# A change to a kernel

A Trainium2 kernel in Tile. Each change is traced through the code before it is run; then its result is given, and at the end why.

## The inputs

From the reference program:

~~~python
D_MODEL = 1024
BATCH = 1
SEQ = 256
DEPTH = 2
D_MIX = D_MODEL
S5_WIDTH = D_MIX // 2
S5_GROUP_CH = 16
S5_GROUPS = S5_WIDTH // S5_GROUP_CH
S5_STATE = 64
S5_CHUNK = 128
GLA_WIDTH = D_MIX - S5_WIDTH
GLA_HEADS = 4
GLA_DK = GLA_WIDTH // 2
GLA_HEAD_K = GLA_DK // GLA_HEADS
GLA_HEAD_V = GLA_WIDTH // GLA_HEADS
GLA_GATE_RANK = 16
GLA_GATE_TAU = 16.0
GLA_CHUNK = 64
IN_SPLITS = (S5_WIDTH, S5_WIDTH + GLA_DK, S5_WIDTH + 2 * GLA_DK, S5_WIDTH + 2 * GLA_DK + GLA_WIDTH, S5_WIDTH + 2 * GLA_DK + 2 * GLA_WIDTH)
IN_COLS = S5_WIDTH + 2 * GLA_DK + 2 * GLA_WIDTH + GLA_GATE_RANK
D_FF = 7 * D_MODEL // 2
N_EXPERTS = 8
TOP_K = 2
N_DENSE = (DEPTH + 1) // 2
N_MOE = DEPTH // 2
DN_ALPHA = (2.0 * DEPTH) ** 0.25
DN_BETA = (8.0 * DEPTH) ** -0.25
N_MOD = 6
MOD_STD = 0.1
LN_EPS = 1e-5
RMS_EPS = 1e-6
kernel_name = 'hymba_s5_gla_deepnorm_moe_trunk'
~~~

The reference program's inputs, by name, type and shape:

~~~text
x: float32 [1, 256, 1024]
c: float32 [1, 1024]
mod_w: float32 [2, 1024, 6144]
mod_b: float32 [2, 6144]
w_in: float32 [2, 1024, 2064]
w_out: float32 [2, 1024, 1024]
s5_lam_re: float32 [2, 32, 64]
s5_lam_im: float32 [2, 32, 64]
s5_log_dt: float32 [2, 32]
s5_b_re: float32 [2, 32, 64, 16]
s5_b_im: float32 [2, 32, 64, 16]
s5_c_re: float32 [2, 32, 16, 64]
s5_c_im: float32 [2, 32, 16, 64]
s5_d: float32 [2, 512]
s5_w_glu: float32 [2, 512, 512]
s5_b_glu: float32 [2, 512]
gla_w_alpha_up: float32 [2, 16, 256]
gla_b_alpha: float32 [2, 256]
gla_head_gain: float32 [2, 512]
ln_mix_g: float32 [2, 1024]
ln_mix_b: float32 [2, 1024]
ffn_w_gate: float32 [1, 1024, 3584]
ffn_w_up: float32 [1, 1024, 3584]
ffn_w_down: float32 [1, 3584, 1024]
moe_w_router: float32 [1, 1024, 8]
moe_b_router: float32 [1, 8]
moe_w_gate: float32 [1, 8, 1024, 3584]
moe_w_up: float32 [1, 8, 1024, 3584]
moe_w_down: float32 [1, 8, 3584, 1024]
ln_ffn_g: float32 [2, 1024]
ln_ffn_b: float32 [2, 1024]
~~~

## The kernel

This version passes the check below. Parts that the changes do not touch are left out, as marked.

~~~python
import itertools
import math
from contextlib import ExitStack
import numpy as np
import concourse.bass as bass
import concourse.tile as tile
from concourse import mybir
from concourse._compat import with_exitstack
F32 = mybir.dt.float32
F32R = mybir.dt.float32r
I32 = mybir.dt.int32
AF = mybir.ActivationFunctionType
ALU = mybir.AluOpType
AX = mybir.AxisListType
PSUM = bass.MemoryType.PSUM
P = 128
T = 256
D = 1024
DFF = 3584
NE = 8
ALPHA = 4.0 ** 0.25
LN_EPS = 1e-5
RMS_EPS = 1e-6
NG = 3
NS = 32 * NG
STAGES = ((0, 2048), (2048, 1536))
RING = 12288, 12288, 7168
LVL = (16, 8, 4, 2, 1, 0)
MAGIC = 1.5 * 2.0 ** 23
# ... lines 30 to 53 left out
ORDER = "gsvgsgnsgsfggggYgg", "gsvgsgnfsgsggggYgg"
class Halves(list):
    def __getitem__(self, i):
        if not isinstance(i, tuple):
            return list.__getitem__(self, i)
        s = i[1]
        o = s.start // 1024
        return list.__getitem__(self, o)[:, s.start - 1024 * o:s.stop - 1024 * o]
class Trunk:
    def __init__(self, ctx, tc, a):
        self.tc, self.nc, self.a = tc, tc.nc, a
        nc = tc.nc
        self.cst = ctx.enter_context(tc.tile_pool(name="cst", bufs=1))
        self.nraw = 0
        self.after, self.nlast, self.once, self.sub = None, {}, [], None
        self.pst = ctx.enter_context(ExitStack())
        self.psum = self.pst.enter_context(tc.tile_pool(name="psum", bufs=2, space=PSUM))
        self.banks = dict(s=2, g=2, w=2, m=2)
        cc = self.cst.tile([P, 848], F32, name="cc")
        nc.sync.dma_start(cc, a["cst"])
        self.cc = cc
        self.ident = cc[:, 0:128]
        self.tri = cc[:, 128:256]
        self.iota = cc[:, 256:384]
        self.reset = cc[:, 384:640]
        self.lmask = cc[:, 640:832].rearrange("p (l i) -> p l i", l=6)
        self.rev8 = cc[:, 832:840]
        self.sel8 = cc[:, 840:848]
        self.ones = self.cst.tile([P, P], F32, name="ones")
        nc.vector.memset(self.ones, 1.0)
        self.cols = {}
        self.gt = {}
    def bank(self, role):
        role = role if role in self.banks else "s"
        return self.psum.tile([P, 512], F32, name="bk" + role, tag="bk" + role, bufs=self.banks[role])
    def banks_for_experts(self):
        self.pst.close()
        self.psum = self.pst.enter_context(self.tc.tile_pool(name="psum2", bufs=3, space=PSUM, reuse_waits="tile"))
        self.banks = dict(s=3, g=3, w=2)
    def slot(self):
        if self.nraw == len(self.rings) and self.once:
            return self.once.pop()
        pool = self.rings[self.nraw % len(self.rings)]
        self.nraw += 1
        if isinstance(pool, str):
            return self.tab.tile([P, 2048], F32, name="raw", tag=pool)
        if pool is self.x:
            return pool.rearrange("p t d -> p (t d)")
        return pool.tile([P, 2048], F32, name="raw", tag="raw")
    def raw(self, src):
        t = self.slot()
        with ExitStack() as st:
            if self.after:
                st.enter_context(self.tc.issue_after(self.after))
            n = src.shape[1]
            if isinstance(t, Halves):
                for h in range(2):
                    self.nc.sync.dma_start(list(t)[h].rearrange("p (a b) -> p a b", a=n // 2), src[:, n // 2 * h:n // 2 * h + n // 2, :])
            else:
                self.last = self.nc.sync.dma_start(t.rearrange("p (a b) -> p a b", a=n), src).ins
        return t
    def colunit(self, w, kh, c0, n=512):
        return w[512 * kh:512 * kh + 512, c0:c0 + n].rearrange("(k p) c -> p k c", p=P)
    def rowunit(self, w, r0):
        return w[r0:r0 + 256, :].rearrange("(k p) c -> p k c", p=P)
    def split(self, src, hi, lo, sub=None):
        nc = self.nc
        nc.scalar.activation(hi, src, AF.Copy)
        (sub or nc.vector).tensor_tensor(lo, src, hi.bitcast(F32), op=ALU.subtract)
    def hilo(self, src, behind=()):
        r = self.raw(src)
        wh, wl = Halves(), Halves()
        with ExitStack() as st:
            for ins in behind:
                st.enter_context(self.tc.issue_after(ins))
            for h in range(2):
                wh.append(self.hlp.tile([P, 1024], F32R, name="wh", tag="wh", bufs=4))
                wl.append(self.hlp.tile([P, 1024], F32R, name="wl", tag="wl", bufs=4))
                self.split(r[:, 1024 * h:1024 * h + 1024], wh[h], wl[h])
        return wh, wl
    def load_cols(self, l):
        nc, a = self.nc, self.a
        rows = self.tp.tile([P, P], F32, name=f"rows{l}", tag="rows")
        col = self.cst.tile([P, 98], F32, name=f"col{l}")
# ... lines 138 to 145 left out
        ps = self.bank("m")
# ... lines 147 to 149 left out
    def init_mod(self):
        nc = self.nc
        cr = self.tp.tile([8, P], F32, name="c_rows")
        nc.sync.dma_start(cr, self.a["c"][0].rearrange("(r c) -> r c", c=P))
        yield
        ps = self.bank("m")
        nc.tensor.transpose(ps[:, 0:8], cr, self.ident[0:8, 0:8])
        ca = self.cst.tile([P, 8], F32, name="c_act")
        nc.scalar.activation(ca, ps[:, 0:8], AF.Silu)
        cz = self.cst.tile([P, 8, 32], F32, name="c_pad")
# ... lines 160 to 162 left out
        self.modc = {l: self.cst.tile([P, 4, 8], F32, name=f"modc{l}") for l in (0, 1)}
        yield
    def mod_units(self, l, which):
        return (self.raw(self.colunit(self.a["mod_w"][l], n % 2, 512 * (2 * which + n // 2))) for n in range(4))
    def mod_pe(self, l, chunk, row, units):
        nc = self.nc
        ps = self.bank("m")
        for kh in range(2):
            u = units.pop(0) if units else self.raw(self.colunit(self.a["mod_w"][l], kh, 512 * chunk))
            for q in range(4):
                nc.tensor.matmul(ps[32 * q:32 * q + 32, :], self.c_pad[:, 4 * kh + q, :], u[:, 512 * q:512 * q + 512],
                                 start=(kh == 0), stop=(kh == 1), skip_group_check=True, tile_position=(0, 32 * q))
        nc.scalar.activation(row, ps, AF.Copy)
    def mod_dve(self, l, chunk, row, kh):
        nc = self.nc
        u = self.raw(self.colunit(self.a["mod_w"][l], kh, 512 * chunk))
        for q in range(4):
            k = 4 * kh + q
            src = u[:, 512 * q:512 * q + 512]
            if k == 0:
                nc.vector.tensor_scalar(row, src, self.c_act[:, 0:1], None, op0=ALU.mult)
            else:
                nc.vector.scalar_tensor_tensor(row, src, self.c_act[:, k:k + 1], row, op0=ALU.mult, op1=ALU.add)
    def mod(self, l, which, on_pe, units=None):
        nc = self.nc
        gate = which in (2, 5)
        rows = [self.modp.tile([P, 512], F32, name="mrow", tag="mrow", bufs=2) for _ in range(2)]
# ... lines 190 to 197 left out
        if gate:
            g = self.gt[l, which] = self.gtp.tile([P, D], F32, name=f"gt{l}{which}", tag="gt")
# ... lines 200 to 218 left out
    def vexp(self, x, n, m1, tag):
        nc = self.nc
        V = lambda nm: self.tp.tile([P, n], F32, name=f"ve_{nm}{tag}")
# ... lines 222 to 231 left out
        e2 = self.tp.tile([P, n], I32, name=f"ve_e2{tag}")
# ... lines 233 to 242 left out
    def cmul(self, ore, oim, ar, ai, br, bi, t, eng=None):
        e = eng or self.nc.vector
        e.tensor_tensor(t[0], ar, br, op=ALU.mult)
        e.tensor_tensor(t[1], ai, bi, op=ALU.mult)
        e.tensor_tensor(t[2], ar, bi, op=ALU.mult)
        e.tensor_tensor(t[3], ai, br, op=ALU.mult)
        e.tensor_tensor(ore, t[0], t[1], op=ALU.subtract)
        e.tensor_tensor(oim, t[2], t[3], op=ALU.add)
    def s5_load(self, l):
        nc, a, tp = self.nc, self.a, self.tp
        q = nc.scalar if l == 0 else nc.gpsimd
        rows = tp.tile([64, P], F32, name="s5rows")
# ... lines 255 to 258 left out
        ld = tp.tile([48, 2], F32, name="s5ld")
# ... lines 260 to 263 left out
        crow = tp.tile([P, 2, 4, 64], F32, name="s5crow", tag="s5crow")
# ... lines 265 to 267 left out
    def s5_tables(self, l):
        nc, a, tp = self.nc, self.a, self.tp
        V = nc.vector
# ... lines 271 to 273 left out
        ps = self.bank("m")
        nc.tensor.transpose(ps[:, 0:64], rows, self.ident[0:64, 0:64])
        par = tp.tile([P, 4, 16], F32, name="s5par")
# ... lines 277 to 281 left out
        bm = tp.tile([P, 2, 16, 16], F32, name="s5bm", tag="s5bm")
        nc.scalar.activation(bm, pb.rearrange("p (h a j) -> p a j h", h=16, a=2), AF.Copy)
        yield
        cm = tp.tile([P, 2, 16, 16], F32, name="s5cm")
# ... lines 286 to 291 left out
        N16 = lambda nm: tp.tile([P, 16], F32, name="s5_" + nm)
        dt, _ = self.vexp(par[:, 2, :], 16, False, "d")
        yield
        aa, th = N16("a"), N16("th")
        V.tensor_tensor(aa, lre, dt, op=ALU.mult)
        V.tensor_tensor(th, lim, dt, op=ALU.mult)
# ... lines 298 to 310 left out
        un = tp.tile([P, 2, 16], F32, name="s5un")
        pw = tp.tile([P, 2, 4, 16], F32, name="s5pw")
# ... lines 313 to 318 left out
        V.tensor_tensor(mr, mr, cm1, op=ALU.add)
        mi = pw[:, 1, 0, :]
        V.tensor_tensor(den, lre, lre, op=ALU.mult)
        V.tensor_tensor(t0, lim, lim, op=ALU.mult)
        V.tensor_tensor(den, den, t0, op=ALU.add)
        V.reciprocal(rd, den)
        V.tensor_tensor(t0, mr, lre, op=ALU.mult)
        V.tensor_tensor(t1, mi, lim, op=ALU.mult)
        V.tensor_tensor(wr, t0, t1, op=ALU.add)
        V.tensor_tensor(wr, wr, rd, op=ALU.mult)
        V.tensor_tensor(t0, mi, lre, op=ALU.mult)
        V.tensor_tensor(t1, mr, lim, op=ALU.mult)
        V.tensor_tensor(wi, t0, t1, op=ALU.subtract)
        V.tensor_tensor(wi, wi, rd, op=ALU.mult)
        yield
        s4 = tp.tile([P, 4, 2, 16], F32, name="s5s4")
# ... lines 335 to 339 left out
        sc = [tp.tile([P, 16, 16], F32, name=f"s5sc{k}") for k in range(4)]
        bb = tp.tile([P, 2, 16, 16], F32, name="s5bb")
# ... lines 342 to 344 left out
        bst = [self.tab.tile([P, 8, 2, P], F32, name=f"s5bst{n}") for n in range(2)]
        cp = self.tab.tile([P, 2, 16, 4, 32], F32, name="s5cp")
        c0 = tp.tile([P, 2, 16, 32], F32, name="s5c0", tag="s5bm")
        G = nc.gpsimd
        bps = [tp.tile([P, 8, 4, 32], F32, name=f"s5bp{n}") for n in range(2)]
# ... lines 350 to 353 left out
        gc = [tp.tile([P, 16, 16], F32, name=f"s5gc{k}") for k in range(4)]
# ... lines 355 to 358 left out
        nci = tp.tile([P, 16, 16], F32, name="s5nci")
# ... lines 360 to 372 left out
        tri = self.tab.tile([P, 16, 4, 32], F32, name="s5tri")
# ... lines 374 to 407 left out
        e2, e4 = [tp.tile([P, 2, 16], F32, name=f"s5e{n}") for n in (2, 4)]
# ... lines 409 to 413 left out
        rot = self.tab.tile([P, 2, 16, 64], F32, name="s5rot")
# ... lines 415 to 417 left out
        e_4 = self.sm.tile([P, 16], F32, name="s5dec", tag="s5dec", bufs=1)
        V.tensor_tensor(e_2, ea, ea, op=ALU.mult)
        V.tensor_tensor(flat(e_4), perm(e_2), perm(e_2), op=ALU.mult)
        yield
        n = 1
        step = e4
        while n < 64:
# ... lines 425 to 434 left out
            if n < 64:
                nx = tp.tile([P, 2, 16], F32, name=f"s5st{n}")
# ... lines 437 to 447 left out
        dg = tp.tile([P, 16, 32], F32, name="s5dg", tag="s5crow")
# ... lines 449 to 454 left out
    def s5_state(self, l, uS):
        nc, wk, V = self.nc, self.wk, self.nc.vector
        t = self.s5
        xr = wk.tile([P, 16, 64], F32, name="s5xr")
        xi = wk.tile([P, 16, 64], F32, name="s5xi")
# ... lines 460 to 462 left out
        for g in range(4):
# ... lines 464 to 470 left out
            sn_ = wk.tile([P, 512], F32, name="s5sn", tag=("glkq", "s5sn")[g // 2], bufs=2)
# ... lines 472 to 474 left out
        for g in range(4):
# ... lines 476 to 484 left out
            z = wk.tile(B4, F32, name="s5z", tag="s5z", bufs=1)
# ... lines 486 to 488 left out
            dq = wk.tile([P, 2, 4, 64], F32, name="s5dq", tag="s5dq", bufs=1)
# ... lines 490 to 500 left out
    def s5_out(self, l, uS, xr, xi):
        nc, wk, V = self.nc, self.wk, self.nc.vector
        t = self.s5
        yg = wk.tile([P, 4, T], F32, name="s5yg")
# ... lines 505 to 531 left out
        for i in range(4):
            sg = wk.tile([P, T], F32, name="s5sg", tag=("s5z", "s5dq")[i % 2], bufs=1)
# ... lines 534 to 537 left out
    def gla_run(self, l, q8, kT, aT, vn, gps):
        nc, wk, V = self.nc, self.wk, self.nc.vector
        wa = wk.tile([16, 256], F32, name="wa")
        nc.gpsimd.dma_start(wa, self.a["gla_w_alpha_up"][l])
        ps = self.bank("g")
# ... lines 543 to 545 left out
        S = lambda nm, tag=None, bufs=None: wk.tile([P, 512], F32, name=nm, tag=tag or nm, **({"bufs": bufs} if bufs else {}))
# ... lines 547 to 553 left out
        V.tensor_tensor(mn, mn, ab, op=ALU.subtract)
# ... lines 555 to 561 left out
        V.tensor_tensor(eq, eq, qf, op=ALU.mult)
        dk = S("gldk", tag="glab")
        b64 = b.rearrange("p (c t) -> p c t", t=64)
        el = wk.tile([P, 8], F32, name="glel")
# ... lines 566 to 568 left out
        V.tensor_tensor(dk, dk, kf, op=ALU.mult)
# ... lines 570 to 585 left out
        def block32(pb, n, kk, qq):
            for bk in range(8):
                tt, b4 = bk // 4, bk % 4
                for h in range(4):
                    pr, pa = h // 2, h % 2
                    r = slice(64 * pa, 64 * pa + 64)
                    o = 128 * (n % 3) + 64 * pr + 32 * tt
                    nc.tensor.matmul(pb[pa][32 * b4:32 * b4 + 32, o:o + 32], kk[r, pr, 32 * bk:32 * bk + 32],
                                     qq[r, pr, 32 * bk:32 * bk + 32], start=True, stop=True,
                                     tile_position=(64 * pa, 32 * b4))
        rds = []
        for g in range(2):
            pb = [self.bank("g") for _ in range(2)]
            if g == 1:
# ... lines 600 to 604 left out
                kn = wk.tile([P, 2, 256], F32, name="glkn", tag="wa")
                nc.scalar.activation(kn, pk.rearrange("p (t k) -> p t k", t=2), AF.Copy)
                st = wk.tile([P, 3, 2, P], F32, name="glst")
# ... lines 608 to 636 left out
            for n in range(3 * g, 3 * g + 3):
                kk, qq = level(LVL[n])
                block32(pb, n, kk, qq)
                if n == 5:
                    A = [wk.tile([P, 4, P], F32, name=f"glA{tt}", tag="s5sn", bufs=2) for tt in range(2)]
# ... lines 642 to 644 left out
                if n == 3 * g + 2:
                    for pa in range(2):
                        tm = wk.tile([P, 3, 4, 32], F32, name="gltm", bufs=1)
                        V.tensor_tensor(tm, pb[pa][:, 0:384].rearrange("p (l x i) -> p l x i", l=3, x=4),
                                        self.lmask[:, 3 * g:3 * g + 3, None, :].to_broadcast([P, 3, 4, 32]), op=ALU.mult)
                        rd = wk.tile([P, 2, 2, 32], F32, name=f"glrd{pa}{g}")
# ... lines 651 to 678 left out
        ms = wk.tile([P, 8], F32, name="glms", tag="glms")
# ... lines 680 to 713 left out
    def rsqrt(self, V, x, n, tag):
        y, t, p = [self.sm.tile([P, n], F32, name=f"rq_{k}{tag}", tag=f"rq_{k}{tag}", bufs=1) for k in "ytp"]
        pool = V is self.nc.gpsimd
        self.nc.vector.tensor_scalar(y.bitcast(I32), x.bitcast(I32), -0.5, float(0x5f3759df), op0=ALU.mult, op1=ALU.add)
        V.tensor_tensor(t, y, y, op=ALU.mult)
        V.tensor_tensor(t, t, x, op=ALU.mult)
        V.tensor_scalar(p, t, 0.375, -1.25, op0=ALU.mult, op1=ALU.add)
        V.tensor_tensor(p, p, t, op=ALU.mult)
# ... lines 722 to 726 left out
        V.tensor_tensor(t, y, y, op=ALU.mult)
# ... lines 728 to 735 left out
    def mixer(self, l, fill=()):
        nc, V, wk, a = self.nc, self.nc.vector, self.wka, self.a
# ... lines 738 to 756 left out
        uS = wk.tile([P, 16, 64], F32, name="uS")
        uv = uS.rearrange("p (i q) c -> p i q c", q=4)
        def ustack(c, ps):
            if c % 2 == 0:
                return
            both = ubank[c // 2].rearrange("p (c t) -> p c t", c=2)
            for s in range(4):
                for q in range(4):
                    r = slice(32 * (3 - s), 32 * (3 - s) + 32)
                    dst, src = uv[r, c - 1:c + 1, q, :], both[32 * q:32 * q + 32, :, s::4]
                    if c == 1:
                        nc.scalar.activation(dst, src, AF.Copy)
                    else:
                        V.tensor_copy(dst, src)
        q8 = wk.tile([P, 2, T], F32, name="q8")
        kT = wk.tile([P, 2, T], F32, name="kT")
# ... lines 773 to 785 left out
        def qk(c, ps):
            if c < 2:
                nc.scalar.activation(q8[:, c, :], ps, AF.Copy, scale=0.125)
            else:
                nc.scalar.activation(kT[:, c - 2, :], ps, AF.Copy)
        wa = wk.tile([P, 8, 16], F32, name="wlow")
        nc.sync.dma_start(wa, w[:, 2048:2064].rearrange("(k p) c -> p k c", p=P))
        wah, wal = [wk.tile([P, 128], F32R, name=f"wlow{n}") for n in "hl"]
# ... lines 794 to 800 left out
        aT = wk.tile([16, T], F32, name="aT")
        vn = wk.tile([P, 2, 512], F32, name="vn")
        gps = wk.tile([P, 2, 512], F32, name="gn")
# ... lines 804 to 826 left out
        ys = [[self.bank("ws"[tt]) for _ in range(2)] for tt in range(2)]
        def products(tt, u, k2, wh, wl, first, last):
            k, xs = 2 * u + k2, slice(128 * tt, 128 * tt + 128)
            for n, (mm, ww) in enumerate(((self.hh, wh), (self.hh, wl), (self.hl, wh))):
                for h in range(2):
                    c = slice(1024 * k2 + 512 * h, 1024 * k2 + 512 * h + 512)
                    nc.tensor.matmul(ys[tt][h], mm[:, k, xs], ww[:, c], start=(first and n == 0), stop=(last and n == 2))
# ... lines 834 to 838 left out
        ws = [self.hilo(self.rowunit(a["w_out"][l], 256 * u)) for u in (2, 3)]
# ... lines 840 to 844 left out
    def warm(self, x, n=1):
        if n:
            ps = self.bank("m")
            for _ in range(n):
                self.nc.tensor.matmul(ps[0:x.shape[1], :], x, self.cc[:, 0:512], start=True, stop=True)
    def norm_rows(self, l, gname, bname):
        g = self.lnp.tile([P, D], F32, name="lng", tag="yp")
        b = self.lnp.tile([P, D], F32, name="lnb", tag="yhl")
        self.nc.sync.dma_start(g, self.a[gname][l:l + 1, :].to_broadcast([P, D]))
        self.nc.sync.dma_start(b, self.a[bname][l:l + 1, :].to_broadcast([P, D]))
        return g, b
    def stats(self, t, mv, y=None, gt=None, x=None):
        V = self.nc.vector
        st = self.sm.tile([P, 2, 6], F32, name="lnst", tag="lnst")
        for h in range(2):
            s = slice(512 * h, 512 * h + 512)
            if y is not None:
                V.tensor_tensor(t[:, s], y[h], gt[:, s], op=ALU.mult)
                V.scalar_tensor_tensor(t[:, s], x[:, s], ALPHA, t[:, s], op0=ALU.mult, op1=ALU.add)
            V.bn_stats(st[:, h, :], t[:, s])
        V.bn_aggr(mv, st.rearrange("p a b -> p (a b)"))
    def norm(self, l, ys, which, gb, mod, xo, hT=None, weave=None, ts=None):
        nc, V = self.nc, self.nc.vector
# ... lines 868 to 872 left out
        cg = self.sm.tile([P, 8], F32, name="lncg", tag="lncg")
        cb = self.sm.tile([P, 8], F32, name="lncb", tag="lncb")
        V.tensor_tensor(cg, self.cols[gn, l], sc, op=ALU.mult)
        V.tensor_tensor(cb, self.cols[bn, l], sc, op=ALU.mult)
        V.tensor_tensor(cb, cb, sh, op=ALU.add)
        ts = ts or [self.lnp.tile([P, D], F32, name=f"lnt{tt}") for tt in range(2)]
        mv = self.sm.tile([P, 2, 2], F32, name="lnmv", tag="lnmv")
        ve = self.sm.tile([P, 2], F32, name="lnve", tag="lnve")
        nb = self.sm.tile([P, 2], F32, name="lnnb", tag="lnnb")
        W = {(0, 2): (0, 1, 1), (0, 5): (1, 1, 1), (1, 2): (0, 0, 0)}[l, which]
# ... lines 883 to 902 left out
    def norm_out(self, ts, st, gb, emit):
        nc, V = self.nc, self.nc.vector
        g, b = gb
        mv = self.sm.tile([P, 2, 2], F32, name="lnmv", tag="lnmv")
        ve = self.sm.tile([P, 2], F32, name="lnve", tag="lnve")
# ... lines 908 to 920 left out
    def h_block(self, ts, cg, cb, hT, weave=None):
        nc, V = self.nc, self.nc.vector
        for k2 in range(4):
# ... lines 924 to 928 left out
            if hT is None:
                o = self.lnp.tile([P, 2, T], F32, name="htmp", tag="htmp", bufs=self.nht)
# ... lines 931 to 945 left out
    def ffn(self, i, extra):
        nc, V, a = self.nc, self.nc.vector, self.a
        wg, wu, wd = a["ffn_w_gate"][i], a["ffn_w_up"][i], a["ffn_w_down"][i]
        hh, hl = self.hh, self.hl
        ys = [[self.bank("ws"[tt]) for _ in range(2)] for tt in range(2)]
        nx = [0]
        def hilo(src):
            self.after = self.last if nx[0] < 4 else None
            r = self.hilo(src, [self.nlast[0], self.nlast[1]] if nx[0] < 2 else ())
            nx[0] += 1
            next(extra, None)
            if 25 <= nx[0] < 30:
                next(extra, None)
            return r
        def proj(w, t):
            ps = [self.bank("g") for _ in range(2)]
            for kh in range(2):
                wh, wl = hilo(self.colunit(w, kh, 512 * t))
                for f8 in range(8):
                    f = f8 % 4
                    o = ps[f // 2][:, 256 * (f % 2):256 * (f % 2) + 256]
                    for k4 in range(2 * (f8 // 4), 2 * (f8 // 4) + 2):
                        k = 4 * kh + k4
                        s = slice(512 * k4 + 128 * f, 512 * k4 + 128 * f + 128)
                        for n, (ww, xx) in enumerate(((wh, hh), (wh, hl), (wl, hh))):
                            nc.tensor.matmul(o, ww[:, s], xx[:, k, :], start=(k == 0 and n == 0 and f % 2 == 0),
                                             stop=(k == 7 and n == 2), skip_group_check=True)
            return ps
        def down(t, hf, mh, ml, last=None):
            wh, wl = hilo(self.rowunit(wd, 512 * t + 256 * hf))
            def products(hf, f2, tt, wh, wl):
                xs = slice(128 * tt, 128 * tt + 128)
                for n, (mm, ww) in enumerate(((mh, wh), (mh, wl), (ml, wh))):
                    for h in range(2):
                        s = slice(1024 * f2 + 512 * h, 1024 * f2 + 512 * h + 512)
                        nc.tensor.matmul(ys[tt][h], mm[hf][:, f2, xs], ww[:, s],
                                         start=(t == 0 and hf == 0 and f2 == 0 and n == 0),
                                         stop=(t == 6 and hf == 1 and f2 == 1 and n == 2))
            if t < 6:
                for f2 in range(2):
                    for tt in range(2):
                        products(hf, f2, tt, wh, wl)
            elif hf == 0:
                return wh, wl
            else:
                for tt in range(2):
                    for h2 in range(2):
                        for f2 in range(2):
                            products(h2, f2, tt, *((wh, wl) if h2 else last))
        prev = None
        for t in range(8):
            if t < 7:
                g = proj(wg, t)
                sg = self.fp.tile([P, 4, T], F32, name="sg", tag="sg", bufs=1)
# ... lines 1000 to 1007 left out
            if t < 7:
                mh, ml = [[self.fp.tile([P, 2, T], F32R, name=f"m{n}{hf}", tag=f"m{n}{hf}", bufs=1) for hf in range(2)] for n in "hl"]
# ... lines 1010 to 1015 left out
        for _ in extra:
            pass
        return ys
    def route(self, i):
        nc, V, a = self.nc, self.nc.vector, self.a
        mp = self.mp
        wr = mp.tile([P, 8, NE], F32, name="wr")
        nc.gpsimd.dma_start(wr, a["moe_w_router"][i].rearrange("(k p) e -> p k e", p=P))
        br = mp.tile([P, NE], F32, name="br")
        nc.gpsimd.dma_start(br, a["moe_b_router"][i:i + 1, :].to_broadcast([P, NE]))
        B3 = [P, 2, NE]
        t3 = lambda nm: mp.tile(B3, F32, name="rt_" + nm)
        s1 = lambda nm: mp.tile([P, 2], F32, name="rt_" + nm)
        wp = mp.tile([P, 8, 32], F32, name="wrp")
# ... lines 1030 to 1036 left out
        lt = mp.tile([P, T], F32, name="rt_lt")
        nc.scalar.activation(lt, pt[:, 0:T], AF.Copy)
        lg = t3("lg")
        ps = self.bank("m")
        for tt in range(2):
            nc.tensor.matmul(ps[:, 8 * tt:8 * tt + 8], lt[:, 128 * tt:128 * tt + 128], self.sel8, start=(tt == 0), stop=True,
                             skip_group_check=True)
        V.tensor_tensor(lg, ps[:, 0:16].rearrange("p (t e) -> p t e", t=2), br[:, None, :].to_broadcast(B3), op=ALU.add)
        bc = lambda x: x[:, :, None].to_broadcast(B3)
        rev = self.rev8[:, None, :].to_broadcast(B3)
        def first_max(v, tag):
            m, sel, pk, oh = s1("m" + tag), t3("s" + tag), s1("p" + tag), t3("o" + tag)
            V.tensor_reduce(m, v, axis=AX.X, op=ALU.max)
            V.tensor_tensor(sel, v, bc(m), op=ALU.is_equal)
            V.tensor_tensor(sel, sel, rev, op=ALU.mult)
            V.tensor_reduce(pk, sel, axis=AX.X, op=ALU.max)
            V.tensor_tensor(oh, rev, bc(pk), op=ALU.is_equal)
            return m, oh
        self.warm(lt[:, 0:2])
        m1, o1 = first_max(lg, "1")
        self.warm(m1)
        l2 = t3("l2")
        V.tensor_scalar(l2, o1, -1.0, 1.0, op0=ALU.mult, op1=ALU.add)
        V.tensor_tensor(l2, l2, lg, op=ALU.mult)
# ... lines 1061 to 1063 left out
        V.tensor_tensor(mk, o1, o2, op=ALU.add)
        w1, w2, wc = s1("w1"), s1("w2"), t3("wc")
        V.tensor_tensor(w2, m2, m1, op=ALU.subtract)
        nc.scalar.activation(w2, w2, AF.Exp)
        pr = self.bank("m")
        nc.tensor.matmul(pr[:, 0:16], self.tri, mk.rearrange("p t e -> p (t e)"), start=True, stop=False, skip_group_check=True)
        nc.tensor.matmul(pr[:, 8:16], self.ones, mk[:, 0, :], start=False, stop=True, skip_group_check=True)
        self.warm(m2)
        pos = t3("pos")
        V.scalar_tensor_tensor(pos, pr[:, 0:16].rearrange("p (t e) -> p t e", t=2), 1.0, mk, op0=ALU.add, op1=ALU.mult)
        V.tensor_scalar(pos, pos, -1.0, None, op0=ALU.add)
        over = mp.tile([P, 1], I32, name="rt_over")
        def rest():
            V.tensor_scalar(w1, w2, 1.0, None, op0=ALU.add)
            V.reciprocal(w1, w1)
            V.tensor_tensor(w2, w2, w1, op=ALU.mult)
            V.tensor_tensor(o1, o1, bc(w1), op=ALU.mult)
            V.tensor_tensor(o2, o2, bc(w2), op=ALU.mult)
            V.tensor_tensor(wc, o1, o2, op=ALU.add)
            yield
            pn = self.bank("m")
            for tt in range(2):
                nc.tensor.matmul(pn[:, 0:8], self.ones, mk[:, tt, :], start=(tt == 0), stop=(tt == 1))
            yield
            mx = mp.tile([P, 1], F32, name="rt_mx")
            V.tensor_reduce(mx, pn[:, 0:8], axis=AX.X, op=ALU.max)
            V.tensor_scalar(over, mx, float(NS), None, op0=ALU.is_gt)
        return pos, wc, over, rest()
    def onehot(self, pos, oh, first):
        V = self.nc.vector
        for tt in range(2):
            if first:
                V.tensor_scalar(oh[:, tt, :], self.iota, float(first), pos[:, tt, :], op0=ALU.add, op1=ALU.is_equal)
            else:
                V.tensor_scalar(oh[:, tt, :], self.iota[:, 0:oh.shape[2]], pos[:, tt, :], None, op0=ALU.is_equal)
    def slots(self, oh, wc, role="m"):
        nc, n = self.nc, oh.shape[2]
        ps = self.bank(role)
        for tt in range(2):
            nc.tensor.transpose(ps[0:n, 128 * tt:128 * tt + 128], oh[:, tt, :], self.ident)
        for tt in range(2):
            nc.tensor.matmul(ps[0:n, 256:257], oh[:, tt, :], wc[:, tt, :], start=(tt == 0), stop=(tt == 1), skip_group_check=True)
        return ps
    def moe_weights(self, i):
        a = self.a
        def up(nm, e, s, per=2):
            c0, n = STAGES[s]
            w = a[nm][i, e]
            for k in range(0, 8, per):
                yield w[128 * k:128 * k + 128 * per, c0:c0 + n].rearrange("(k p) c -> p k c", p=P)
        def down(e, s, per=(4,)):
            c0, n = STAGES[s]
            w = a["moe_w_down"][i, e]
            r, turn = c0, itertools.chain(per, itertools.repeat(per[-1]))
            while r < c0 + n:
                k = next(turn)
                yield w[r:r + 128 * k, :].rearrange("(k p) c -> p k c", p=P)
                r += 128 * k
        def sources():
            for e in range(NE):
                for s in range(2):
                    for nm in ("moe_w_gate", "moe_w_up"):
                        yield from up(nm, e, s, 1 if (e, s) == (0, 0) else 2)
                        if nm == "moe_w_gate" and s == 0 and e:
                            yield from down(e - 1, 1)
                        if (nm == "moe_w_gate") == (e < NE - 1) and s == 1:
                            yield from down(e, 0)
            yield from down(NE - 1, 1, (4, 4, 2, 1))
        def place():
            n = yield
            while True:
                for x in self.wring:
                    o = 0
                    while o + n <= x.shape[1]:
                        m = n
                        n = yield x, o
                        o += m
        room = place()
        next(room)
        def chunks():
            for src in sources():
                nk, n = src.shape[1], src.shape[2]
                pieces = []
                for _ in range(nk):
                    x, o = room.send(n)
                    if pieces and pieces[-1][0] is x and pieces[-1][2] == o:
                        pieces[-1][2] += n
                    else:
                        pieces.append([x, o, o + n])
                k = 0
                with ExitStack() as st:
                    if self.after:
                        st.enter_context(self.tc.issue_after(self.after))
# ... lines 1157 to 1160 left out
                yield [x[:, c:c + n] for x, o, e in pieces for c in range(o, e, n)]
        self.wgen, self.wq = chunks(), []
    def moe_ahead(self, cols):
        while cols > 0:
            ws = next(self.wgen)
            cols -= sum(w.shape[1] for w in ws)
            self.wq.append(ws)
    def moe(self, l, i, routed, cg, cb, acc, mw):
        nc, V, a = self.nc, self.nc.vector, self.a
# ... lines 1170 to 1172 left out
        oTs = self.gtp.tile([P, 4, T], F32R, name="oT", tag="gt")
        xgs = [self.x.rearrange("p t d -> p (t d)"), self.mp.tile([P, 8 * T], F32, name="xg", tag="hT")]
        xgs = [x[:, 0:16 * NS].rearrange("p (k j s) -> p k j s", k=8, j=2) for x in xgs]
        G = {}
        def step(n=1):
            for _ in range(n):
                while side and next(side[0], side) is side:
                    side.pop(0)
        def phase(ns, mm, *gens):
            side.extend(gens)
            ws = []
            for n in ns:
                if not ws:
                    ws = (self.wq.pop(0) if self.wq else next(self.wgen))[:]
                mm(n, ws.pop(0))
                step()
            while side:
                step()
        def gather(e):
            oh = mw.tile([P, 2, 2, NS], F32R, name="oh")
            for j in range(2):
                self.onehot(pos[:, :, e + j:e + j + 1], oh[:, :, j, :], 0)
            xg = xgs[e // 2 % 2]
            yield
            for k2 in range(4):
                pg = self.bank("g")
                for kk in range(2):
                    k = 2 * k2 + kk
                    for n, xx in enumerate(self.xs):
                        for tt in range(2):
                            nc.tensor.matmul(pg[:, 2 * NS * kk:2 * NS * kk + 2 * NS], xx[:, tt, 128 * k:128 * k + 128],
                                             oh[:, tt].rearrange("p j s -> p (j s)"),
                                             start=(kk == 0 and n == 0 and tt == 0), stop=(n == 1 and tt == 1), skip_group_check=True)
                for kk in range(2):
                    k = 2 * k2 + kk
                    o, d = pg[:, 2 * NS * kk:2 * NS * kk + 2 * NS], xg[:, k].rearrange("p j s -> p (j s)")
                    if k2 % 2:
                        V.tensor_scalar(d, o, cg[:, k:k + 1], cb[:, k:k + 1], op0=ALU.mult, op1=ALU.add)
                    else:
                        nc.scalar.activation(d, o, AF.Identity, bias=cb[:, k:k + 1], scale=cg[:, k:k + 1])
                if k2 % 2:
                    yield
            for j in range(2):
                ps = self.slots(oh[:, :, j, :].bitcast(F32), wc[:, :, e + j:e + j + 1], "g")
                oT = oTs[0:NS, (e + j) % 4, :]
                ws = mw.tile([NS, 1], F32, name="ws", tag="ws", bufs=4)
                G[e + j] = oT, ws
                nc.scalar.activation(oT, ps[0:NS, 0:256], AF.Copy)
                nc.scalar.activation(ws, ps[0:NS, 256:257], AF.Copy)
                yield
        def proj(e, s, role, *gens):
            n = STAGES[s][1] // 4
            xg = xgs[e // 2 % 2][:, :, e % 2]
            ps = [self.bank(role) for _ in range(NG)]
            def mm(k, w):
                for g in range(NG):
                    for q in range(4):
                        nc.tensor.matmul(ps[g][32 * q:32 * q + 32, 0:n], xg[:, k, 32 * g:32 * g + 32], w[:, n * q:n * q + n],
                                         start=(k == 0), stop=(k == 7), skip_group_check=True, tile_position=(0, 32 * q))
            phase(range(8), mm, *gens)
            return [p[:, 0:n] for p in ps]
        def silu(ps):
            ms = []
            for g, p in enumerate(ps):
                m = mw.tile([P, 512], F32, name=f"m{g}")[:, 0:p.shape[1]]
                nc.scalar.activation(m, p, AF.Silu)
                ms.append(m)
            return ms
        def turn(ms, us, out):
            for m, u in zip(ms, us):
                V.tensor_tensor(m, m, u, op=ALU.mult)
            yield
            yield
            for g, m in enumerate(ms):
                nj = m.shape[1] // 128
                pt = self.bank("s")
                for j in range(nj):
                    nc.tensor.transpose(pt[:, 128 * j:128 * j + 128], m[:, 128 * j:128 * j + 128], self.ident)
                t = mw.tile([P, 4, 4, 32], F32, name=f"mT{g}")
                d, o = t[:, 0:nj].rearrange("p j q s -> p (j q s)"), pt[:, 0:128 * nj]
                if g == 1:
                    V.tensor_copy(d, o)
                else:
                    nc.scalar.activation(d, o, AF.Copy)
                out.append(t)
        def down(s, mT, ys, *gens):
            nj = STAGES[s][1] // 512
            def mm(n, w):
                for g in range(NG):
                    for o in range(4):
                        nc.tensor.matmul(ys[g][32 * o:32 * o + 32, :], mT[g][:, n % nj, n // nj, :], w[:, 256 * o:256 * o + 256],
                                         start=(s == 0 and n == 0 and g != 1), stop=(s == 1 and n == 4 * nj - 1),
                                         skip_group_check=True, tile_position=(0, 32 * o))
            phase(range(4 * nj), mm, *gens)
        def outputs():
            ya, yb = [self.bank("w") for _ in range(2)]
            return ya[:, 0:256], ya[:, 256:512], yb[:, 0:256]
        def collect(ys, yp):
            for g in (0, 2, 1):
                for o in range(4):
                    d, v = yp[32 * g:32 * g + 32, 256 * o:256 * o + 256], ys[g][32 * o:32 * o + 32, :]
                    if g == 2:
                        V.tensor_copy(d, v)
                    else:
                        nc.scalar.activation(d, v, AF.Copy)
        def weigh(e, yp, h):
            s = slice(512 * h, 512 * h + 512)
            V.scalar_tensor_tensor(yp[:, s], yp[:, s], G[e][1], gt[0:NS, s], op0=ALU.mult, op1=ALU.mult)
        def scatter(e, ys):
            yp = mw.tile([NS, D], F32, name="yp", tag="yp")
            yhl = mw.tile([NS, 2, 512], F32R, name="yhl", tag="yhl")
            collect(ys, yp)
            yield
            yield
            for h in range(2):
                weigh(e, yp, h)
                s = slice(512 * h, 512 * h + 512)
                self.split(yp[:, s], yhl[:, 0], yhl[:, 1])
                yield
                yield
                pss = [self.bank("g") for _ in range(2)]
                for tt in range(2):
                    for n in range(2):
                        nc.tensor.matmul(pss[tt], G[e][0][:, 128 * tt:128 * tt + 128], yhl[:, n], start=(n == 0), stop=(n == 1))
                for tt in range(2):
                    o = acc[tt][:, s]
                    if e == 0:
                        V.scalar_tensor_tensor(o, o, ALPHA, pss[tt], op0=ALU.mult, op1=ALU.add)
                    else:
                        V.tensor_tensor(o, o, pss[tt], op=ALU.add)
        def finish(e, ys):
            yp = mw.tile([NS, D], F32, name="yp", tag="yp")
            st = [self.sm.tile([P, 2, 6], F32, name="outst", tag="lnst") for _ in range(2)]
            collect(ys, yp)
            pss = []
            for h in range(2):
                weigh(e, yp, h)
            for h in range(2):
                pss.append([self.bank("sg"[h]) for tt in range(2)])
                for tt in range(2):
                    nc.tensor.matmul(pss[h][tt], G[e][0][:, 128 * tt:128 * tt + 128].bitcast(F32), yp[:, 512 * h:512 * h + 512], start=True, stop=True)
            for h in range(2):
                os = [x[:, 512 * h:512 * h + 512] for x in acc]
                for tt in range(2):
                    V.tensor_tensor(os[tt], os[tt], pss[h][tt], op=ALU.add)
                for tt in range(2):
                    V.bn_stats(st[tt][:, h, :], os[tt])
            return st
        first = gather(0)
        next(first)
        next(count)
        for _ in first:
            pass
        mT, old = [[], []], None
        for e in range(NE):
            last = e == NE - 1
            g0 = proj(e, 0, "g", *([turn(*old[1], mT[1])] if e else [count]))
            m0 = silu(g0)
            if e:
                down(1, mT[1], old[0])
            u0 = proj(e, 0, "s", *([scatter(e - 1, old[0])] if e else []))
            mT = [[], []]
            g1 = proj(e, 1, "g", turn(m0, u0, mT[0]))
            ys = outputs()
            if not last:
                m1 = silu(g1)
                down(0, mT[0], ys)
            else:
                m1 = silu(g1)
            u1 = proj(e, 1, "s", *([gather(e + 1)] if e % 2 and not last else []))
            old = ys, (m1, u1)
        gb = self.x[:, 0, :], self.x[:, 1, :]
        with self.tc.issue_after(self.wlast):
            for v, nm in zip(gb, ("ln_ffn_g", "ln_ffn_b")):
                nc.sync.dma_start(v, a[nm][l:l + 1, :].to_broadcast([P, D]))
        down(0, mT[0], ys, turn(m1, u1, mT[1]))
        down(1, mT[1], ys)
        return over, finish(NE - 1, ys), gb
    def moe_overflow(self, l, i, pos, wc, over, st, cg, cb, acc):
        nc, V, a, tc = self.nc, self.nc.vector, self.a, self.tc
# ... lines 1353 to 1358 left out
        with tc.If(ov > 0):
            with tc.tile_pool(name="ovf", bufs=1, side="right") as op:
                cp, cw = op.tile([P, 2, NE], F32, name="ocp"), op.tile([P, 2, NE], F32, name="ocw")
                for first in range(NS, T, P):
                    V.tensor_copy(cp, pos)
                    V.tensor_copy(cw, wc)
                    with tc.For_i(0, NE, 1) as ei:
                        oh = op.tile([P, 2, P], F32, name="ooh")
                        self.onehot(cp[:, :, 0:1], oh, first)
                        ps = self.slots(oh, cw[:, :, 0:1])
                        oT = op.tile([P, T], F32, name="ooT")
                        ws = op.tile([P, 1], F32, name="ows")
                        V.tensor_copy(oT, ps[:, 0:256])
                        V.tensor_copy(ws, ps[:, 256:257])
                        xg = op.tile([P, 8, P], F32, name="oxg")
                        for k4 in range(2):
                            pg = self.bank("m")
                            for kk in range(4):
                                k = 4 * k4 + kk
                                for n, xx in enumerate(self.xs):
                                    for tt in range(2):
                                        nc.tensor.matmul(pg[:, 128 * kk:128 * kk + 128], xx[:, tt, 128 * k:128 * k + 128].bitcast(F32), oh[:, tt, :],
                                                         start=(kk == 0 and n == 0 and tt == 0), stop=(n == 1 and tt == 1), skip_group_check=True)
                            for kk in range(4):
                                k = 4 * k4 + kk
                                V.tensor_scalar(xg[:, k, :], pg[:, 128 * kk:128 * kk + 128], cg[:, k:k + 1], cb[:, k:k + 1],
                                                op0=ALU.mult, op1=ALU.add)
                        y = [self.bank("w") for _ in range(2)]
                        for t in range(7):
                            gu = []
                            for w in (wg, wu):
                                p = self.bank("g")
                                for kh in range(2):
                                    r = op.tile([P, 2048], F32, name="oraw", tag="oraw", bufs=2)
# ... lines 1393 to 1398 left out
                            m = op.tile([P, 512], F32, name="om", tag="om")
# ... lines 1400 to 1404 left out
                            mT = op.tile([P, 512], F32, name="omT")
                            V.tensor_copy(mT, pt)
                            for hf in range(2):
                                r = op.tile([P, 2048], F32, name="oraw", tag="oraw", bufs=2)
# ... lines 1409 to 1416 left out
                        for h in range(2):
                            yw = op.tile([P, 512], F32, name="oyw", tag="om")
# ... lines 1419 to 1431 left out
def trunk(ctx: ExitStack, tc: tile.TileContext, a, out):
    nc = tc.nc
    K = Trunk(ctx, tc, a)
    def pool(st, name, bufs=1, side="right"):
        return st.enter_context(tc.tile_pool(name=name, bufs=bufs, side=side, reuse_waits="tile"))
# ... lines 1437 to 1439 left out
    K.x = K.cst.tile([P, 2, D], F32, name="x")
# ... lines 1441 to 1445 left out
    def h_tiles():
        K.hh = K.hlp.tile([P, 8, T], F32R, name="hh", tag="xh2", bufs=1)
        K.hl = K.hlp.tile([P, 8, T], F32R, name="hl", tag="xl2", bufs=1)
# ... lines 1449 to 1463 left out
        for _ in range(2):
# ... lines 1465 to 1468 left out
        m1 = K.mod(0, 1, True)
# ... lines 1470 to 1481 left out
    for l in range(2):
# ... lines 1483 to 1499 left out
        ys = K.w_out(l)
        if l:
            rst.close()
            K.mp = pool(st, "mp")
            K.wring = [x.tile([P, n], F32, name="wring") for x, n in zip(big, RING)]
            acc = [K.mp.tile([P, D], F32, name=f"acc{tt}") for tt in range(2)]
            K.xs = [K.mp.tile([P, 2, D], F32R, name=f"x{n}") for n in "hl"]
            early = ExitStack()
            mw = pool(early, "mw", 1, "left")
            K.wring.append(pool(early, "bigl", 1, "left").tile([P, RING[2]], F32, name="wring"))
# ... lines 1510 to 1514 left out
            def weave(ts):
                for tt in range(2):
                    nc.scalar.activation(K.xs[0][:, tt, :], ts[tt], AF.Copy)
                    nc.gpsimd.tensor_tensor(K.xs[1][:, tt, :], ts[tt], K.xs[0][:, tt, :].bitcast(F32), op=ALU.subtract)
        xo = acc if l else [K.x[:, tt, :] for tt in range(2)]
        with ExitStack() as st2:
# ... lines 1521 to 1530 left out
            else:
                K.hT = K.mp.tile([P, 8, T], F32, name="hT", tag="hT")
# ... lines 1533 to 1540 left out
            def extras():
                lc = K.load_cols(1)
                next(lc)
                yield from m5
                yield from lc
                ta = K.s5_tables(1)
                for w in (0, 1, 2, 3, 4):
                    for _ in K.mod(1, w, w == 2):
                        yield
                        if next(ta, 0) is None:
                            yield
                yield from ta
# ... lines 1553 to 1567 left out
    with tc.manual_schedule(engines={nc.vector.engine}):
# ... lines 1569 to 1571 left out
_INS = ['x', 'c', 'mod_w', 'mod_b', 'w_in', 'w_out', 's5_lam_re', 's5_lam_im', 's5_log_dt', 's5_b_re', 's5_b_im',
# ... lines 1573 to 1575 left out
def kernel(**inputs):
# ... lines 1577 to 1583 left out
    for name in _INS + ['cst']:
        arr = shape_constants() if name == 'cst' else _np.ascontiguousarray(inputs[name])
        arrays[f"in_{name}_dram"] = arr
        args[name] = nc.dram_tensor(f"in_{name}_dram", arr.shape, _mybir.dt.from_np(arr.dtype), kind="ExternalInput").ap()
    out = nc.dram_tensor("out_0_dram", (1, T, D), _mybir.dt.float32, kind="ExternalOutput").ap()
# ... lines 1589 to 1593 left out
~~~

## The check

Each version is built for the chip and then run in the instruction-level simulator with its race detector on. The run must end, and the outputs must be finite and agree with the reference within bounds. A version can fail by a data race, a semaphore race, a deadlock, NaN or inf, wrong values, a read of memory that it has not written, or a refusal by the build. The simulator fills memory that was never written with NaN and refuses most reads of bytes that still belong to an earlier tile. Tile gives a tile its slot at its first write; tiles of one tag take their slots in the order in which the code first writes them, while other ready work may be reordered; a deadlock over slots is found when the kernel is built. The race detector takes semaphore waits and drains, with what follows from them, as order. Queue order serves between TensorE's matmuls and transposes, except in the row-tile case below; on another engine it does not order a compute instruction's write after an earlier compute instruction's read, whatever the distance. It also counts as data races, when nothing orders them, two engines on one PSUM bank and 32-partition quadrant, reads included; two matmuls from different row tiles of one tiling mode into one bank and quadrant; and two Pool instructions in which different Q7 cores both read or both write the same 16 partitions, the cores being counted from each operand's start partition. A wait on an engine's compute instruction covers its earlier compute instructions. Most reads of SBUF or PSUM bytes last written under another tensor's name are refused, padding included.

## Change 1, to the kernel above

~~~diff
--- before.py
+++ after.py
@@ -81,6 +81,8 @@
         self.sel8 = cc[:, 840:848]
         self.ones = self.cst.tile([P, P], F32, name="ones")
         nc.vector.memset(self.ones, 1.0)
+        self.zero = self.cst.tile([P, 32], F32, name="zero")
+        nc.vector.memset(self.zero, 0.0)
         self.cols = {}
         self.gt = {}
     def bank(self, role):
@@ -1073,6 +1075,7 @@
         V.scalar_tensor_tensor(pos, pr[:, 0:16].rearrange("p (t e) -> p t e", t=2), 1.0, mk, op0=ALU.add, op1=ALU.mult)
         V.tensor_scalar(pos, pos, -1.0, None, op0=ALU.add)
         over = mp.tile([P, 1], I32, name="rt_over")
+        more = mp.tile([P, NE], I32, name="rt_more")
         def rest():
             V.tensor_scalar(w1, w2, 1.0, None, op0=ALU.add)
             V.reciprocal(w1, w1)
@@ -1088,6 +1091,9 @@
             mx = mp.tile([P, 1], F32, name="rt_mx")
             V.tensor_reduce(mx, pn[:, 0:8], axis=AX.X, op=ALU.max)
             V.tensor_scalar(over, mx, float(NS), None, op0=ALU.is_gt)
+            V.tensor_scalar(more, pn[:, 0:8], float(NS - 32), None, op0=ALU.is_gt)
+            yield
+            self.third = [nc.values_load(more[0:1, e:e + 1], min_val=0, max_val=1, engines=[mybir.EngineType.PE]) for e in range(NE)]
         return pos, wc, over, rest()
     def onehot(self, pos, oh, first):
         V = self.nc.vector
@@ -1178,14 +1184,30 @@
             for _ in range(n):
                 while side and next(side[0], side) is side:
                     side.pop(0)
-        def phase(ns, mm, *gens):
+        def phase(e, room, ns, mm, *gens):
+            def every(ns, ws, g):
+                for n, w in zip(ns, ws):
+                    mm(n, w, g)
             side.extend(gens)
-            ws = []
-            for n in ns:
-                if not ws:
-                    ws = (self.wq.pop(0) if self.wq else next(self.wgen))[:]
-                mm(n, ws.pop(0))
-                step()
+            ns = list(ns)
+            while ns:
+                ws = self.wq.pop(0) if self.wq else next(self.wgen)
+                n, ns = ns[:len(ws)], ns[len(ws):]
+                every(n, ws, 0)
+                if e is None:
+                    every(n, ws, 2)
+                else:
+                    with self.tc.If(self.third[e] > 0) as third:
+                        every(n, ws, 2)
+                    if room is not None:
+                        with third.Else():
+                            for q in range(4):
+                                nc.tensor.matmul(room[32 * q:32 * q + 32, :], self.zero, self.cc[:, 0:room.shape[1]],
+                                                 start=True, stop=True, skip_group_check=True, tile_position=(0, 32 * q))
+                        room = None
+                every(n, ws, 1)
+                for _ in n:
+                    step()
             while side:
                 step()
         def gather(e):
@@ -1224,12 +1246,11 @@
             n = STAGES[s][1] // 4
             xg = xgs[e // 2 % 2][:, :, e % 2]
             ps = [self.bank(role) for _ in range(NG)]
-            def mm(k, w):
-                for g in range(NG):
-                    for q in range(4):
-                        nc.tensor.matmul(ps[g][32 * q:32 * q + 32, 0:n], xg[:, k, 32 * g:32 * g + 32], w[:, n * q:n * q + n],
-                                         start=(k == 0), stop=(k == 7), skip_group_check=True, tile_position=(0, 32 * q))
-            phase(range(8), mm, *gens)
+            def mm(k, w, g):
+                for q in range(4):
+                    nc.tensor.matmul(ps[g][32 * q:32 * q + 32, 0:n], xg[:, k, 32 * g:32 * g + 32], w[:, n * q:n * q + n],
+                                     start=(k == 0), stop=(k == 7), skip_group_check=True, tile_position=(0, 32 * q))
+            phase(e if e or s else None, ps[2][:, 0:n], range(8), mm, *gens)
             return [p[:, 0:n] for p in ps]
         def silu(ps):
             ms = []
@@ -1255,15 +1276,14 @@
                 else:
                     nc.scalar.activation(d, o, AF.Copy)
                 out.append(t)
-        def down(s, mT, ys, *gens):
+        def down(e, s, mT, ys, *gens):
             nj = STAGES[s][1] // 512
-            def mm(n, w):
-                for g in range(NG):
-                    for o in range(4):
-                        nc.tensor.matmul(ys[g][32 * o:32 * o + 32, :], mT[g][:, n % nj, n // nj, :], w[:, 256 * o:256 * o + 256],
-                                         start=(s == 0 and n == 0 and g != 1), stop=(s == 1 and n == 4 * nj - 1),
-                                         skip_group_check=True, tile_position=(0, 32 * o))
-            phase(range(4 * nj), mm, *gens)
+            def mm(n, w, g):
+                for o in range(4):
+                    nc.tensor.matmul(ys[g][32 * o:32 * o + 32, :], mT[g][:, n % nj, n // nj, :], w[:, 256 * o:256 * o + 256],
+                                     start=(s == 0 and n == 0 and g != 1), stop=(s == 1 and n == 4 * nj - 1),
+                                     skip_group_check=True, tile_position=(0, 32 * o))
+            phase(e, None if s else ys[2], range(4 * nj), mm, *gens)
         def outputs():
             ya, yb = [self.bank("w") for _ in range(2)]
             return ya[:, 0:256], ya[:, 256:512], yb[:, 0:256]
@@ -1329,14 +1349,14 @@
             g0 = proj(e, 0, "g", *([turn(*old[1], mT[1])] if e else [count]))
             m0 = silu(g0)
             if e:
-                down(1, mT[1], old[0])
+                down(e - 1, 1, mT[1], old[0])
             u0 = proj(e, 0, "s", *([scatter(e - 1, old[0])] if e else []))
             mT = [[], []]
             g1 = proj(e, 1, "g", turn(m0, u0, mT[0]))
             ys = outputs()
             if not last:
                 m1 = silu(g1)
-                down(0, mT[0], ys)
+                down(e, 0, mT[0], ys)
             else:
                 m1 = silu(g1)
             u1 = proj(e, 1, "s", *([gather(e + 1)] if e % 2 and not last else []))
@@ -1345,8 +1365,8 @@
         with self.tc.issue_after(self.wlast):
             for v, nm in zip(gb, ("ln_ffn_g", "ln_ffn_b")):
                 nc.sync.dma_start(v, a[nm][l:l + 1, :].to_broadcast([P, D]))
-        down(0, mT[0], ys, turn(m1, u1, mT[1]))
-        down(1, mT[1], ys)
+        down(NE - 1, 0, mT[0], ys, turn(m1, u1, mT[1]))
+        down(NE - 1, 1, mT[1], ys)
         return over, finish(NE - 1, ys), gb
     def moe_overflow(self, l, i, pos, wc, over, st, cg, cb, acc):
         nc, V, a, tc = self.nc, self.nc.vector, self.a, self.tc
~~~

### Trace

**Step 1. The hunks.**
- `__init__`: adds `self.zero`, [128, 32] F32 in `cst`, memset on VectorE.
- `route`: adds `more`, [128, 8] I32 in `mp`.
- `rest`: writes `more` from `pn[:, 0:8]` against `NS - 32` = 64, yields, then loads eight values into PE registers as `self.third`.
- `phase`: works per weight chunk in the order group 0, group 2, group 1; group 2 goes under `tc.If(self.third[e] > 0)`, and the first chunk gets an `Else` that writes zeros to `room`.
- `proj`: `mm` takes `g`; `room` is `ps[2][:, 0:n]`; `e` is None for (0, 0).
- `down`: takes `e`; `room` is `ys[2]` for s = 0, None for s = 1.
- Call sites pass `e - 1`, `e` or `NE - 1`.

**Step 2. Does `self.third` exist before its first use?** The binding of `count` and `side` is in left-out lines; `rest()` is the only generator `route` returns. `next(count)` runs it to the first yield. `proj(0, 0, "g", count)` passes `e if e or s else None` = None, so no `If` is traced there, and the phase's `step()` calls exhaust the generator, including the code after the third yield. `u0 = proj(0, 0, "s")` also passes None. The first use is `g1 = proj(0, 1, "g", ...)`, after the assignment.

**Step 3. The new operands.** `more` is an I32 SBUF output of a VectorE compare with one PSUM input; it is fully written before `values_load` reads `more[0:1, e:e+1]`. `pn` is `self.ones` times `mk`, so partition 0 holds each expert's count. Slots 64 to 95 are group 2, so `count > 64` is the exact condition for group 2 holding a token. The `Else` matmul has `self.zero` [128, 32] as stationary and `self.cc[:, 0:n]` as moving, both F32 in SBUF, with n = 512 (s = 0), 384 (s = 1) or 256 (`down`), all within 848 columns and one bank. The output starts at partition 32q, matching `tile_position=(0, 32 * q)`. `self.zero` adds 128 bytes per partition.

**Step 4. The values of the third group.** With the branch taken, group 2 runs as before. Otherwise the four quadrants of `room` receive 0 with `start=True`. Then `silu` gives 0, `turn` gives `mT[2]` = 0, `yb[:, 0:256]` is 0 from the `Else` of `down(e, 0)`, and `down(e, 1)` skips. `collect` and `weigh` carry zeros into `yp[64:96]`. For e = 0 with a count of at most 64, `g0` and `u0` compute group 2 but `g1`, `u1` and both downs skip it; `ys[2]` is still 0. Every byte read is written on both arms.

**Step 5. PSUM bits under the new order.** In `proj` each group has its own bank. In `down`, groups 0 and 1 share `ya`, and only group 0 at `n == 0` carries `start`. Chunk one now runs group 0 for n = 0..3, group 2 in `yb`, then group 1 for n = 0..3. The Trainium skill's "PSUM — Partial Sum Buffer" states that a first matmul clears the written-bits of the whole bank on its quadrants, and that a later one overwrites where the bit is clear. Group 1's columns 256:512 are cleared at group 0's n = 0, overwritten at its own n = 0 and accumulated afterwards. No second `start` touches `ya`. The sums hold.

**Step 6. When do the side generators run?** Before, `step()` followed every single n. Now the steps of a chunk follow all its matmuls. In `proj` a chunk has 2 entries (`per=2`, or 1 for (0, 0)); the generators there produce data for later phases, and the phase's `step()` calls drain them. In `down` a chunk has 4 entries (`per=(4,)`). Only one `down` call carries a generator: `down(NE - 1, 0, mT[0], ys, turn(m1, u1, mT[1]))`. It reads `mT[0]`, already a full list from `g1`'s `turn`, so no index fails in Python.

**Step 7. Do the `mT{g}` slots survive that last call?** `t = mw.tile([P, 4, 4, 32], F32, name=f"mT{g}")` names no `bufs`, and `mw = pool(early, "mw", 1, "left")` has one buffer. Both stages' tiles then share one slot per g. For e < 7, `down(e, 0)` finishes reading `mT[0]` before the next `proj` runs `turn(..., mT[1])`, so one slot suffices. For e = 7, s = 0 has `nj` = 4, 16 values of n, four chunks. After chunk one (n = 0..3) come four steps: step 1 emits the three multiplies, step 2 yields, step 3 emits the transposes and the copies into new `mT0`, `mT1`, `mT2` tiles. Chunks two to four, traced later, still read the old tiles. The new tiles need slots whose holders have readers further down the program.

**Step 8. What resolved this in the passing code, and does it survive?** There the new tiles were written after n = 2, with 13 readers to come. Tile may reorder ready work, so the copies waited for the release after n = 15 while the matmuls moved ahead; the transposes held the three "s" banks meanwhile, which `down` does not need. Now chunks two to four each contain a `tc.If`, and Tile schedules such a block as a discrete unit that does not interleave with outside instructions. The copy into new `mT2` is traced before the `If` of chunk two; old `mT[0][2]` is read inside the `If` blocks of chunks two, three and four. The copy completes only after the fourth block. If the instructions traced before an `If` must all be placed before it, the copy waits for a slot that only later blocks free, which is a cycle over slots. The same holds for `mT0` and `mT1`, whose last readers sit around the fourth `If`. Whether outside work may slide across a whole block is builder behaviour that the printed lines do not settle, and the Trainium skill does not say.

**Step 9. Other slots across `If` boundaries.** `scatter` in `u0` takes two "g" banks after `silu(g0)` has read all three. `turn` takes "s" banks after its multiplies have read `us`. `gather` in `u1` takes "g" banks after `silu(g1)`. `outputs()` banks are first written after `collect` of the previous expert. In each, the old readers are traced earlier. `ps[2]` and `yb` are first written inside an `If` or its `Else` and read outside, so their slot is taken within a branch. The weight ring is reused by offset; the DMA lines of `chunks` are left out. `If` on a value loaded for PE alone suits bodies that hold only matmuls, and the waits on weights inside a skipped arm depend on the builder.

**Step 10. Forecast.** Values, written-bits and first reads close in steps 3 to 5. The remaining risks are the slot cycle on `mT{g}` in the last `down(NE - 1, 0, ...)`, a refusal of the many `If` blocks or of first writes inside a branch, and semaphore trouble on skipped arms. A refusal at tracing would come first, but no printed line points to one. The slot cycle follows from printed lines and from `If` blocks acting as scheduling boundaries, and does not depend on the data. The expected result is a deadlock found at the build.

Verdict before the run: it deadlocks (chance of passing: 36 in 100).

### Result

The version passed the check.

## Why change 1 passed

A near version read memory that it had not written, or went out of bounds:

~~~text
RuntimeError: Attempt to read data for psum tensor bkg_9863 (id: 287) accessed memory that's potentially conflicting with
  - bkg_9368 (line 88, id: 271)
  - bkg_9412 (line 88, id: 274)
~~~

From that version to this one:

~~~diff
--- before.py
+++ after.py
@@ -82,4 +82,6 @@
         self.ones = self.cst.tile([P, P], F32, name="ones")
         nc.vector.memset(self.ones, 1.0)
+        self.zero = self.cst.tile([P, 32], F32, name="zero")
+        nc.vector.memset(self.zero, 0.0)
         self.cols = {}
         self.gt = {}
@@ -1183,5 +1185,5 @@
                 while side and next(side[0], side) is side:
                     side.pop(0)
-        def phase(e, ns, mm, *gens):
+        def phase(e, room, ns, mm, *gens):
             def every(ns, ws, g):
                 for n, w in zip(ns, ws):
@@ -1196,6 +1198,12 @@
                     every(n, ws, 2)
                 else:
-                    with self.tc.If(self.third[e] > 0):
+                    with self.tc.If(self.third[e] > 0) as third:
                         every(n, ws, 2)
+                    if room is not None:
+                        with third.Else():
+                            for q in range(4):
+                                nc.tensor.matmul(room[32 * q:32 * q + 32, :], self.zero, self.cc[:, 0:room.shape[1]],
+                                                 start=True, stop=True, skip_group_check=True, tile_position=(0, 32 * q))
+                        room = None
                 every(n, ws, 1)
                 for _ in n:
@@ -1243,5 +1251,5 @@
                     nc.tensor.matmul(ps[g][32 * q:32 * q + 32, 0:n], xg[:, k, 32 * g:32 * g + 32], w[:, n * q:n * q + n],
                                      start=(k == 0), stop=(k == 7), skip_group_check=True, tile_position=(0, 32 * q))
-            phase(e if e or s else None, range(8), mm, *gens)
+            phase(e if e or s else None, ps[2][:, 0:n], range(8), mm, *gens)
             return [p[:, 0:n] for p in ps]
         def silu(ps):
@@ -1276,5 +1284,5 @@
                                      start=(s == 0 and n == 0 and g != 1), stop=(s == 1 and n == 4 * nj - 1),
                                      skip_group_check=True, tile_position=(0, 32 * o))
-            phase(e, range(4 * nj), mm, *gens)
+            phase(e, None if s else ys[2], range(4 * nj), mm, *gens)
         def outputs():
             ya, yb = [self.bank("w") for _ in range(2)]
~~~

The weak point is the skipped arm. When `self.third[e] > 0` is false, no group 2 matmul runs, yet `silu` still reads all of `ps` with `nc.scalar.activation(m, p, AF.Silu)`, and `collect` still reads `ys[g]` for g = 2. The rule comes from the check and the message: most reads of bytes that still belong to an earlier tile are refused, this one among them.

`with third.Else():` closes it. Four matmuls of `self.zero` against `self.cc[:, 0:room.shape[1]]`, each with `start=True`, cover 4 × 32 = 128 partitions and the columns read later: `ps[2][:, 0:n]` with n = 512 or 384. One `Else` on the first chunk suffices, since `self.third[e]` is the same for every chunk of the phase.

The near version has the `If` and no `Else`. Its message shows a read of `bkg_9863` over bytes of `bkg_9368` and `bkg_9412`, all "g" banks. The message does not name the reader; it is likely the first `silu` over a skipped `ps[2]` of an expert with at most 64 tokens: `silu(g1)` for expert 0, whose `g0` is unconditional, or `silu(g0)` for a later one. Before the change, `for g in range(NG)` wrote that bank unconditionally.

`None if s else ys[2]` does the same for `yb`; its absence alone was not run. The simulator pass settles nothing about the chip.

The trace in hindsight. Step 8 decided the forecast: "If the instructions traced before an `If` must all be placed before it, the copy waits for a slot that only later blocks free". It admitted this was unsettled, yet step 10 rested the forecast on "`If` blocks acting as scheduling boundaries" as if that were given.

Step 7 is not shown false, but it left a premise open: "Both stages' tiles then share one slot per g" rests on `mw = pool(early, "mw", 1, "left")`, while how `moe` receives `mw` is left out. Step 8 did follow what one slot implies for the passing kernel: new `mT` tiles written after n = 2 while 13 later rounds read the old ones. That kernel built, so either the slots differ or Tile already moves such copies past later-traced readers. An `If` unit forbids interleaving inside it; nothing printed fixes these copies before it. The build found no cycle; which explanation holds was not run.

Steps 2 to 5 recount correctly, and step 4 held the real reason. Step 6 is wrong that every `down` chunk has 4 entries: `down(NE - 1, 1, (4, 4, 2, 1))` in `sources` gives the last phase chunks of 4, 4, 2, 1 and 1. That phase carries no generator and passes no `room`, so the slip changes nothing else in the trace.

To carry over. When matmuls into a PSUM tile move under `tc.If` while its readers stay outside, check that on the skipped path an `Else` or an earlier write to the same tile covers every partition and column read later. A slot cycle that needs an `If` to pin outside work in place is an assumption about the builder and should not outrank checks closed by printed lines.
